# A change to a kernel

A Trainium2 kernel in raw Bass. Each change is traced through the code before it is run; then its result is given, and at the end why.

## The inputs

From the reference program:

~~~python
D_MODEL = 1024
BATCH = 1
SEQ = 1024
DEPTH = 1
CHUNK = 64
Q_BLOCK = 128
DIFF_HEADS = 4
DIFF_DH = 64
DIFF_QK_W = DIFF_HEADS * 2 * DIFF_DH
DIFF_V_W = DIFF_HEADS * 2 * DIFF_DH
GLA_HEADS = 4
GLA_DK = 64
GLA_DV = 128
GLA_QK_W = GLA_HEADS * GLA_DK
GLA_V_W = GLA_HEADS * GLA_DV
GLA_RANK = 16
GLA_GATE_NORM = 16.0
IN_WIDTHS = (DIFF_QK_W, DIFF_QK_W, DIFF_V_W,
             GLA_QK_W, GLA_QK_W, GLA_V_W, GLA_V_W, GLA_RANK,
             D_MODEL, D_MODEL)
IN_WIDTH = sum(IN_WIDTHS)
N_EXPERTS = 32
TOP_K = 4
D_FF = D_MODEL
SWIGLU_LIMIT = 7.0
SWIGLU_ALPHA = 1.702
MOE_BLOCK = 128
N_MOD = 6
EPS = 1e-6
kernel_name = 'hybrid_diffattn_gla_moe_block'
_drawn_inputs = setup_inputs
def setup_inputs(seed: int = 0) -> dict:
    key = jax.random.key(seed)
    ks = jax.random.split(key, 26)
    f32 = jnp.float32
    L, D, E, F = DEPTH, D_MODEL, N_EXPERTS, D_FF
    def nrm(k, shape, scale):
        return jax.random.normal(k, shape, f32) * scale
    return {
        'x': nrm(ks[0], (BATCH, SEQ, D), 1.0),
        'c': nrm(ks[1], (BATCH, D), 1.0),
        'w_ada': nrm(ks[2], (L, D, N_MOD * D), D ** -0.5),
        'b_ada': nrm(ks[3], (L, N_MOD * D), 0.02),
        'norm1_g': 1.0 + nrm(ks[4], (L, D), 0.1),
        'w_in': nrm(ks[5], (L, D, IN_WIDTH), D ** -0.5),
        'lambda_q1': nrm(ks[6], (L, DIFF_DH), 0.1),
        'lambda_k1': nrm(ks[7], (L, DIFF_DH), 0.1),
        'lambda_q2': nrm(ks[8], (L, DIFF_DH), 0.1),
        'lambda_k2': nrm(ks[9], (L, DIFF_DH), 0.1),
        'diff_norm_g': 1.0 + nrm(ks[10], (L, 2 * DIFF_DH), 0.1),
        'w_alpha_up': nrm(ks[11], (L, GLA_RANK, GLA_QK_W), GLA_RANK ** -0.5),
        'b_alpha': nrm(ks[12], (L, GLA_QK_W), 0.1),
        'gla_norm_g': 1.0 + nrm(ks[13], (L, GLA_DV), 0.1),
        'w_branch_diff': nrm(ks[14], (L, DIFF_V_W, D), DIFF_V_W ** -0.5),
        'w_branch_gla': nrm(ks[15], (L, GLA_V_W, D), GLA_V_W ** -0.5),
        'w_out': nrm(ks[16], (L, D, D), D ** -0.5),
        'norm2_g': 1.0 + nrm(ks[17], (L, D), 0.1),
        'w_router': nrm(ks[18], (L, D, E), D ** -0.5),
        'b_router': nrm(ks[19], (L, E), 0.01),
        'w_gate_up': nrm(ks[20], (L, E, D, 2 * F), D ** -0.5),
        'b_gate_up': nrm(ks[21], (L, E, 2 * F), 0.01),
        'w_down': nrm(ks[22], (L, E, F, D), F ** -0.5),
        'b_down': nrm(ks[23], (L, E, D), 0.01),
        'final_norm_g': 1.0 + nrm(ks[24], (D,), 0.1),
    }
def setup_inputs(seed=0):
    import zlib
    import numpy as np
    out = dict(_drawn_inputs(seed))
    spreads = {}
    factors = {'lambda_q1': 125.968,
     'lambda_k2': 142.472,
     'b_gate_up': 8.0,
     'b_down': 8.0,
     'lambda_k1': 5.047}
    for name, (base, spread) in spreads.items():
        noise = np.random.default_rng([zlib.crc32(name.encode()), seed]).standard_normal(out[name].shape)
        drawn = base * np.exp(spread * noise) if base else spread * noise
        out[name] = jnp.asarray(drawn.astype(out[name].dtype))
    for name, factor in factors.items():
        out[name] = (out[name] * factor).astype(out[name].dtype)
    return out
~~~

## The kernel

This version passes the check below. Parts that the changes do not touch are left out, as marked.

~~~python
import math
from contextlib import ExitStack
import concourse.bass as bass
from concourse import mybir
F32 = mybir.dt.float32
F32R = mybir.dt.float32r
I32 = mybir.dt.int32
U32 = mybir.dt.uint32
ALU = mybir.AluOpType
ACT = mybir.ActivationFunctionType
AX = mybir.AxisListType.X
P = 128
D = 1024
SEQ = 1024
KT = D // P
NT = SEQ // P
CHUNK = 64
HEADS = 4
DH = 64
DV = 128
RANK = 16
NE = 32
TOPK = 4
FF = 1024
# ... lines 25 to 29 left out
N = 512
SLOTS = 2
GROUP = SLOTS * P
SMALL_BLOCK = P // 2
MAX_ROUNDS = 62
LIST = SEQ
NO_ROW = 8191
LIST_WORDS = 3
CH = 4
FC = FF // CH
# ... lines 40 to 43 left out
def wait_apart(eng, sem, value):
    eng.wait_ge(sem, value)
    eng.sem_inc(PASSED[0], 1)
class Count:
    def __init__(self, eng, sem, base=0):
        self.eng, self.sem, self.base, self.n = eng, sem, base, 0
    def inc(self, ins):
        self.n += 1
        return ins.then_inc(self.sem, 1)
    def wait(self):
        self.eng.wait_ge(self.sem, self.base + self.n)
    def step(self, ins):
        self.inc(ins)
# ... lines 57 to 62 stand in the diff
    return pe.matmul(out, a[1], w[0], start=False, stop=last)
def phase_modulate(nc, m):
    sem, sb = m.sem, m.scoped
    HALF = KT // 2
    TURNED = 3
    RING = 6
    C_ROWS, VEC_ROWS = KT, 2 * KT
    SMALL = C_ROWS + VEC_ROWS + KT + 2
    G_COL = C_ROWS + VEC_ROWS
    with ExitStack() as ctx:
        small = sb(ctx, "small_rows", [SMALL, P], F32)
        cols = sb(ctx, "small_columns", [P, SMALL], F32)
# ... lines 75 to 79 left out
        sq = sb(ctx, "sq0", [P, D], F32)
        st = sb(ctx, "st0", [P, 3, NT], F32)
        vec = sb(ctx, "shift_scale", [P, 2, KT], F32)
        one = sb(ctx, "one_column", [P, 1], F32)
        pt = m.psum(ctx, "pt0", [P, TURNED, SEQ])
        pv = m.psum(ctx, "pv0", [P, 2, N])
        ps = pv[:, 1, P:P + SMALL]
# ... lines 87 to 95 left out
        summed = sem("m_summed")
# ... lines 97 to 109 left out
        block = ctx.enter_context(nc.Block())
# ... lines 111 to 120 left out
        def _(sp):
            for t in range(NT):
                sp.dma_start(xt[:, t], m.x[0, t * P:(t + 1) * P, :]).then_inc(x_in[t], 16)
            w = m.w_ada.rearrange("a r (v n) -> a r v n", n=D)
            for i in range(2 * KT):
                h, k = i // KT, i % KT
                if i >= RING:
                    last = i - RING
                    pe_uses, dve_uses = counts(last + 1)
                    if on_pe(last % KT):
                        sp.wait_ge(by_pe_used, pe_uses)
                    else:
                        sp.wait_ge(part_done, dve_uses)
                sp.dma_start(piece_of(i), w[0, k * P:(k + 1) * P, 0:2, h * N:(h + 1) * N]).then_inc(wada_in[i % RING], 16)
            load_w_in(m, sp, 0, ahead_in)
            sp.wait_ge(ahead_in, 16)
# ... lines 137 to 175 left out
        def _(pool):
            pool.memset(m.ident[:], 0.0).then_inc(const_done, 1)
            pool.wait_ge(const_done, 1)
            pool.affine_select(out=m.ident[:], in_=m.ident[:], compare_op=ALU.not_equal, fill=1.0, base=0,
                               pattern=[[-1, P]], channel_multiplier=1).then_inc(const_done, 1)
            pool.memset(m.eps[:], EPS).then_inc(const_done, 1)
            pool.memset(one[:], 1.0).then_inc(const_done, 1)
# ... lines 183 to 288 left out
    sem, sb = m.sem, m.scoped
# ... lines 290 to 297 left out
        ps = m.psum(ctx, "ps1", [P, 4, N])
# ... lines 299 to 314 left out
        block = ctx.enter_context(nc.Block())
# ... lines 316 to 323 left out
        def _(pool):
            for q in range(1, CHUNKS):
                if q >= 2:
                    pool.wait_ge(lo, (q - 1) * KT)
                load_w_in(m, pool, q, raw_in[q % 2])
# ... lines 329 to 444 left out
def phase_attention(nc, m):
    sem, sb = m.sem, m.scoped
    G = 4
# ... lines 448 to 454 left out
        bias = sb(ctx, "a_bias", [P, 2, SEQ], F32)
# ... lines 456 to 461 left out
        at = sb(ctx, "a_at", [P, SEQ], F32)
        aT = sb(ctx, "a_aT", [P, SEQ], F32)
        sq = sb(ctx, "a_sq", [P, DV], F32)
        kept = sb(ctx, "a_kept", [P, 2 * NT, DV], F32)
        nrm = sb(ctx, "a_nrm", [P, 3, 2 * NT], F32)
# ... lines 467 to 475 left out
        on = at[:].rearrange("p (b j n) -> p b j n", b=2, j=G)
# ... lines 477 to 480 left out
        once_in = sem("a_once_in")
# ... lines 482 to 488 left out
        biased = sem("a_biased")
# ... lines 490 to 497 left out
        sumsq = sem("a_sumsq")
        logd = sem("a_logd")
        rstd = sem("a_rstd")
        normed = sem("a_normed")
        turned_o = sem("a_turned_o")
        hi = sem("a_hi")
        lo = sem("a_lo")
# ... lines 505 to 513 left out
        block = ctx.enter_context(nc.Block())
# ... lines 515 to 843 left out
def phase_gla(nc, m):
    sem, sb = m.sem, m.scoped
    HALF = NT // 2
# ... lines 847 to 867 left out
        sq = sb(ctx, "g_sq", [P, 2, HEADS, DV], F32)
# ... lines 869 to 871 left out
        on = sb(ctx, "g_on", [P, 2, HEADS, DV], F32)
# ... lines 873 to 878 left out
        once_in = sem("g_once_in")
# ... lines 880 to 900 left out
        gated = sem("g_gated")
        summed = sem("g_summed")
        rooted = sem("g_rooted")
# ... lines 904 to 908 left out
        block = ctx.enter_context(nc.Block())
# ... lines 910 to 1009 left out
            def step(a, ab, t, tb, more):
                if t is not None:
                    within(t, tb)
                    between(t, tb, 0)
                if a is not None:
                    turn(a, ab)
                if t is not None:
                    between(t, tb, 1)
                if a is not None:
                    score(a, ab)
                if more:
                    sums(a + 1)
# ... lines 1022 to 1062 left out
            def step(a, ab, t, tb, more):
                if a is not None:
                    copy_turned(a, ab)
                if t is not None:
                    squares(t, tb)
                if more:
                    decay_exps(a + 1, 1 - ab, t is not None)
# ... lines 1070 to 1097 left out
            def scale(a, b):
                dve.wait_ge(tile_in[b], 8 * (a - b) + 16)
                dve.wait_ge(exp_done, a + 2)
                dve.scalar_tensor_tensor(out=qs[:, b, 0], in0=qk[:, b, 0], scalar=DH ** -0.5, in1=ex[:, 0], op0=ALU.mult, op1=ALU.mult).then_inc(scaled_done, 1)
                for j in range(2):
                    dve.tensor_tensor(qs[:, b, 1 + j], qk[:, b, 1], ex[:, 1 + j], ALU.mult).then_inc(scaled_done, 1)
# ... lines 1104 to 1112 left out
            def gate(t, b):
                dve.wait_ge(squared, t + 1)
                dve.wait_ge(v_in[b], 16 * (t - b) + 32)
                dve.tensor_tensor(kept[:, t].rearrange("p (b a) n -> p a b n", a=2), pO[:, :, 0:2],
                                  gr[:, b].rearrange("p (b a n) -> p a b n", b=2, a=2), ALU.mult).then_inc(gated, 1)
# ... lines 1118 to 1129 left out
            def step(a, ab, t, tb, more):
                if a is not None:
                    scale(a, ab)
                if t is not None:
                    update(t, tb, 0)
                    update(t, tb, 1)
                if a is not None:
                    mask(a, ab)
                if t is not None:
                    gate(t, tb)
                    sum_squares(t, tb)
# ... lines 1141 to 1154 left out
    sem, sb = m.sem, m.scoped
# ... lines 1156 to 1159 left out
        gate = sb(ctx, "gate_in", [P, 2, 2, SEQ], F32)
        tmp = sb(ctx, "merge_tmp", [P, 2, N], F32)
        mg = sb(ctx, "merge_out", [P, 2, N], F32)
        ps = m.psum(ctx, "ps3", [P, 2, 2, N])
# ... lines 1164 to 1169 left out
        summed = sem("b_summed")
# ... lines 1171 to 1174 left out
        block = ctx.enter_context(nc.Block())
# ... lines 1176 to 1210 left out
        def _(act):
            act.sem_inc(unit, 4)
            def weights(q, b):
                act.wait_ge(raw_in[b], 16 * (q - b) + 32)
                act.wait_ge(unit, 2 * q + 2)
                act.activation(wH[:, b].rearrange("p k n -> p (k n)"), raw[:, b].rearrange("p j k n -> p (j k n)"), ACT.Copy).then_inc(whi, 1)
            def rest(q, b):
                act.wait_ge(gate_in[b], 16 * (q - b) + 32)
                act.activation(gate[:, b], gate[:, b], ACT.Sigmoid).then_inc(gate_on, 1)
                for half in range(2):
                    u = 2 * q + half
                    act.wait_ge(summed, u + 1)
                    act.activation(m.mTH[:, bass.ds(q, 1), half * N:(half + 1) * N].rearrange("p a n -> p (a n)"), mg[:, half], ACT.Copy).then_inc(hi, 1)
            tiles_ahead(act, weights, rest)
# ... lines 1225 to 1245 left out
        def _(pe):
            pe.sem_inc(scaled, 4)
            def body(q, b):
                pe.wait_ge(wlo, q + 3)
                for half in range(2):
                    u = 2 * q + half
                    pe.wait_ge(scaled, 2 * u + 2)
                    cols = slice(half * N, (half + 1) * N)
                    for j, (oH, oL) in enumerate(((m.aTH, m.aTL), (m.gTH, m.gTL))):
                        for k in range(HEADS):
                            kk = j * HEADS + k
                            ins = three(pe, ps[:, half, j], (wH[:, b, kk], wL[:, b, kk]), (oH[:, k, cols], oL[:, k, cols]), k == 0, k == HEADS - 1)
                    ins.then_inc(unit, 1)
            tiles(pe, body)
def routing_tiles(m, ctx, name, rank_ps=None):
    r, sb, sem = Memory(), m.scoped, m.sem
# ... lines 1262 to 1266 left out
    r.hot = sb(ctx, name + "_hot", [P, 2, TOPK, NE], F32)
    r.mask = sb(ctx, name + "_mask", [P, 2, NE], F32)
    r.rank = sb(ctx, name + "_rank", [P, NE], F32)
    r.at = sb(ctx, name + "_at", [P, TOPK, NE], F32)
    r.slot = sb(ctx, name + "_slot", [P, 2, TOPK], F32)
    r.slotu = m.slotu
    r.wc = sb(ctx, name + "_wc", [P, 2, NE], F32)
    r.ps = m.psum(ctx, name + "_ps", [P, 4, P])
# ... lines 1275 to 1306 left out
        ins = dve.tensor_tensor(m.so_far[:, t], m.so_far[:, t - 1], r.mask[:, b], ALU.add)
    else:
        ins = dve.tensor_copy(m.so_far[:, t], r.mask[:, b])
# ... lines 1310 to 1323 left out
        ins = dve.scalar_tensor_tensor(out=r.wc[:, b], in0=r.hot[:, b, k], scalar=w[:, k:k + 1], in1=r.wc[:, b], op0=ALU.mult, op1=ALU.add)
# ... lines 1325 to 1337 left out
    v.step(dve.scalar_tensor_tensor(out=r.slot[:, b], in0=r.idf[:, b, 0:TOPK], scalar=float(LIST), in1=r.slot[:, b], op0=ALU.mult, op1=ALU.add))
# ... lines 1339 to 1367 left out
    sem, sb = m.sem, m.scoped
# ... lines 1369 to 1374 left out
        x2 = sb(ctx, "o_x2", [P, 2, D], F32)
        h2 = sb(ctx, "o_h2", [P, 2, D], F32)
        h2T = sb(ctx, "o_h2T", [P, D], F32)
        sq = sb(ctx, "o_sq", [P, D], F32)
        nrm = sb(ctx, "o_nrm", [P, NT, 4], F32)
        wr = sb(ctx, "o_wr", [P, KT, NE], F32)
        br = sb(ctx, "o_br", [P, NE], F32)
        ps = m.psum(ctx, "ps4", [P, 2, D])
# ... lines 1383 to 1395 left out
        once_in = sem("o_once_in")
# ... lines 1397 to 1402 left out
        added = sem("o_added")
        sumsq = sem("o_sumsq")
        rooted = sem("o_rooted")
        rstd = sem("o_rstd")
# ... lines 1407 to 1413 left out
        block = ctx.enter_context(nc.Block())
# ... lines 1415 to 1567 left out
    sem, sb = m.sem, m.scoped
# ... lines 1569 to 1602 left out
        block = ctx.enter_context(nc.Block())
        @block.sync
        def _(sp):
            for j in range(4):
                sp.dma_start(braw[j * NE:(j + 1) * NE], m.b_gate_up[0, :, (j // 2) * FF:(j // 2 + 1) * FF]).then_inc(bias_raw, 16)
            for c in range(2):
                for half in range(2):
                    load_gu(m, sp, 0, c, c, half, m.gu_in[c][half])
                load_dn(m, sp, 0, c, c, m.dn_in[c])
            sp.wait_ge(bias_up, 1)
            for j in range(2):
                sp.dma_start(m.hidden_bias[:, j * FF:(j + 1) * FF], braw[2 * j * NE:(2 * j + 1) * NE]).then_inc(bias_kept, 16)
            sp.wait_ge(bias_kept, 32)
# ... lines 1616 to 1637 left out
        def _(act):
            act.wait_ge(r.shifted, 1)
            act.activation(r.sh[:, LAST % 2], r.sh[:, LAST % 2], ACT.Exp).then_inc(r.exped, 1)
            act.wait_ge(bias_up, 1)
            act.activation(m.bias_hl[:], braw[:], ACT.Copy).then_inc(bias_hi, 1)
            for j in range(PIECES):
                act.wait_ge(m.gu_in[0][j // 2], 16)
                gu_high(act, m, 0, j)
        @block.tensor
        def _(pe):
            rank_tokens(pe, m, r, LAST, 0)
            pe.wait_ge(r.counted, 1)
            pe.matmul(pc[0:NE, 0:1], m.so_far[:, LAST], m.ones[:, 0:1], start=True, stop=True).then_inc(filled, 1)
            pe.wait_ge(cum_in, 1)
            pe.matmul(pw[0:NE, 0:2], m.below[0:NE, 0:NE], cnt[:, 2:4], start=True, stop=True)
            pe.matmul(pw[0:NE, 2:6], m.ones[0:NE, 0:NE], cnt[:, 2:6], start=True, stop=True).then_inc(cummed, 1)
            pe.wait_ge(rows_in, 1)
            for j in range(2):
                pe.matmul(ptab[0:1, j * ROWS:(j + 1) * ROWS], m.ones[0:NE, 0:1], rv[:, j], start=True, stop=True)
            pe.matmul(pe_of[:, 0:ROWS], m.ones[0:NE, :], rv[:, 0], start=True, stop=True).then_inc(rows_out, 1)
            turn_weights(pe, m, r, LAST, 0)
# ... lines 1659 to 1755 left out
def phase_experts(nc, m):
    sem, sb = m.sem, m.scoped
    KD = FC // P
    QG = 4
    with ExitStack() as ctx:
        gu_raw, dn_raw, bias, pick = m.gu_raw, m.dn_raw, m.gu_bias, m.pick
        gu_hi, gu_lo = m.gu_hi, m.gu_lo
        dn_hi = sb(ctx, "e_dn_hi", [P, 2, KD, D], F32R)
        dn_lo = sb(ctx, "e_dn_lo", [P, 2, KD, D], F32R)
        xg, rows = m.xg, m.rows
        xT = sb(ctx, "e_xT", [P, SLOTS, KT, P], F32)
# ... lines 1767 to 1770 left out
        a_hi = sb(ctx, "e_a_hi", [P, KD, P], F32R)
        a_lo = sb(ctx, "e_a_lo", [P, KD, P], F32R)
# ... lines 1773 to 1775 left out
        ys = sb(ctx, "e_y", [P, SLOTS, D], F32)
        warm = sb(ctx, "e_warm", [P, 1], F32)
        dest = sb(ctx, "e_dest", [P, 2, SLOTS, 2], I32)
        p_gu = m.psum(ctx, "e_pgu", [P, 2, 2, FC])
        p_dn = m.psum(ctx, "e_pdn", [P, SLOTS, D])
# ... lines 1781 to 1786 left out
        dn_lo_done = sem("e_dn_lo_done")
        hidden = sem("e_hidden")
        x_half_used = sem("e_x_half_used")
        with_bias = sem("e_with_bias")
# ... lines 1791 to 1797 left out
        a_lo_done = sem("e_a_lo_done")
# ... lines 1799 to 1805 left out
        dest_kept = sem("e_dest_kept")
        y_out = sem("e_y_out")
        low_out = sem("e_low_out")
        half_scattered = sem("e_half_scattered")
# ... lines 1810 to 1817 stand in the diff
        def expert_of(eng, r):
            return entry(eng, r, 0, NE - 1)
        def rounds(eng, body):
            def count(j, least, top):
                return eng.value_load(m.rounds[0:1, j:j + 1], min_val=least, max_val=top)
            n, later, both = count(0, 2, MAX_ROUNDS), count(1, 1, MAX_ROUNDS - 1), count(2, 1, MAX_ROUNDS)
# ... lines 1824 to 1842 left out
        def kept(eng, value):
            return value if isinstance(value, int) else eng.snap(value)
        @block.sync
        def _(sp):
            def gu(e, c, b, half):
                load_gu(m, sp, e, c, b, half, gu_in[b][half])
            def dn(e, c, b):
# ... lines 1850 to 1855 stand in the diff
                wait_apart(sp, gu_lo_done, (half + 1) * QG // 2)
                gu(0, 2, 0, half)
            def body(r, U, two, final=False):
                here = expert_of(sp, r)
# ... lines 1860 to 1865 stand in the diff
                    for half in range(2):
                        wait_apart(sp, gu_lo_done, QG * q4 + QG * (c + 1) + (half + 1) * QG // 2)
                        if c == 0 or not final:
                            gu(here if c == 0 else there, (c + 3) % CH, (c + 1) % 2, half)
                        else:
                            sp.sem_inc(gu_in[(c + 1) % 2][half], 16)
                    wait_apart(sp, dn_lo_done, KD * q4 + KD * (c + 1))
                    if c < 2 or not final:
# ... lines 1874 to 1879 stand in the diff
            n = sp.value_load(m.rounds[0:1, 0:1], min_val=1, max_val=MAX_ROUNDS)
            end = sp.value_load(m.rounds[0:1, 1:2], min_val=0, max_val=MAX_ROUNDS)
            with sp.Fori(0, end) as r:
                U = sp.snap(entry(sp, r, 3, 4 * (MAX_ROUNDS * SLOTS)))
                two = entry(sp, r, 2, 1)
                with sp.If(two > 0):
# ... lines 1886 to 1888 left out
            U = sp.snap(entry(sp, end, 3, 4 * (MAX_ROUNDS * SLOTS)))
            two = entry(sp, end, 2, 1)
            with sp.If(two > 0):
                body(end, U, True, True)
# ... lines 1893 to 1903 stand in the diff
            for b in range(2):
# ... lines 1905 to 1910 stand in the diff
                at = entry(pool, r, 1, NE * LIST - P)
                load_rows(m, pool, at)
            def gather(s):
                gather_rows(pool, m, s)
            def choose(r):
                for g in range(2):
                    rows_ = slice(g * 2 * NE, (g + 1) * 2 * NE)
                    pool.tensor_copy(pick[rows_, g], m.pick_of[rows_, bass.ds(r, 1)].to_broadcast([2 * NE, P])).then_inc(picked, 1)
            def add_rows(s, part, done):
                pool.indirect_dma_start(out=m.y_sum[:, :], out_offset=bass.IndirectOffsetOnAxis(ap=dest[0:part.stop - part.start, 0, s, 0:1].bitcast(U32), axis=0),
                                        in_=ys[part, s], in_offset=None, compute_op=ALU.add).then_inc(done, 16)
            def scatter(blocks, r):
                wait_apart(pool, y_out, blocks + 2)
                add_rows(0, slice(0, P), scattered)
                wait_apart(pool, scattered, 16 * r + 16)
            def scatter_halves(blocks, halves):
                wait_apart(pool, y_out, blocks + 2)
# ... lines 1928 to 1931 left out
                pool.sem_inc(pair_ready, 16)
            pool.sem_inc(pair_ready, 16)
# ... lines 1934 to 1938 left out
            pool.tensor_copy(dest[:, 1], rows[:, :, 1:3]).then_inc(dest_kept, 1)
            wait_apart(pool, dest_kept, 1)
            fetch(1)
            def body(r, U, two, first):
                B = kept(pool, U // 4)
# ... lines 1944 to 1950 left out
                pool.tensor_copy(dest[:, 0], dest[:, 1]).then_inc(dest_kept, 1)
# ... lines 1952 to 1954 left out
                wait_apart(pool, dest_kept, 2 * r + 2)
                pool.tensor_copy(dest[:, 1], rows[:, :, 1:3]).then_inc(dest_kept, 1)
                wait_apart(pool, dest_kept, 2 * r + 3)
                fetch(r + 2)
                wait_apart(pool, pick_used, r + 1)
                choose(r + 1)
                wait_apart(pool, picked, 2 * r + 4)
# ... lines 1962 to 1969 stand in the diff
            wait_apart(pool, rows_in, 32 * n + 64)
        @block.tensor
        def _(pe):
# ... lines 1973 to 1975 left out
            pe.sem_inc(y_out, 2)
            def turn_x(r, i):
# ... lines 1978 to 1981 left out
                for k in range(4):
                    kk = 4 * (i % 2) + k
                    ins = pe.transpose(p_xt[:, k * P:(k + 1) * P], xg[:, 1 - i // 2, kk * P:(kk + 1) * P], m.ident[:])
                ins.then_inc(x_turned, 1)
            def turn_a(n):
                pe.wait_ge(activated, n + 2)
                pe.wait_ge(a_lo_done, n + 1)
# ... lines 1989 to 1991 left out
            def both(out, a, w, first, last):
                pe.matmul(out, a, w[0], start=first, stop=False)
                return pe.matmul(out, a, w[1], start=False, stop=last)
            def down(n, q, blocks, c, s):
                pe.wait_ge(a_lo_done, n + 2)
                pe.wait_ge(dn_lo_done, KD * q + KD)
                if c == 0:
                    pe.wait_ge(y_out, blocks - s)
                for half in range(2):
                    cols = slice(half * N, (half + 1) * N)
                    for k in range(KD):
                        w = (dn_hi[:, c % 2, k, cols], dn_lo[:, c % 2, k, cols])
                        begin, end = c == 0 and k == 0, c == CH - 1 and k == KD - 1
                        if s:
                            ins = both(p_dn[:, s, cols], a_hi[:, k], w, begin, end)
                        else:
                            ins = three(pe, p_dn[:, s, cols], (a_hi[:, k], a_lo[:, k]), w, begin, end)
                ins.then_inc(dn_done, 1)
            for i in range(4):
# ... lines 2011 to 2013 left out
                for k in range(4):
                    kk = 4 * half + k
                    ins = pe.transpose(p_dn[:, s, kk * P:(kk + 1) * P], xg[:, s, kk * P:(kk + 1) * P], m.ident[:])
                ins.then_inc(x_turned, 1)
            def body(r, U, two, first):
                B = kept(pe, U // 4)
                q4 = kept(pe, 4 * r)
                ahead = two or first
                for l, c, s, last, (pc, ps) in units(two):
# ... lines 2023 to 2028 left out
                    for k in range(KT):
# ... lines 2030 to 2037 left out
                        if k == KT // 2 and by_pe(two, c, s):
                            if l == 0:
                                pe.wait_ge(picked, 2 * r + 2)
                            to = TOP if s else slice(0, P)
# ... lines 2042 to 2050 left out
                        if c == CH - 1 and last and k == KT // 2 - 1:
                            ins.then_inc(x_half_used, 1)
                    ins.then_inc(hidden, 1)
                    if l or not first:
                        down(n - 1, q4 + (pc if l else -1), B + 2, pc, ps)
                    if s == 0 and c in (1, 2):
# ... lines 2057 to 2063 stand in the diff
                b = c % 2
                if j % 2 == 0:
                    act.wait_ge(gu_in[b][j // 2], 32 * r + 16 * (c // 2) + 16)
                gu_high(act, m, b, j)
            def dn_piece(r, c, j):
# ... lines 2069 to 2071 left out
                act.activation(dn_hi[:, b, j], dn_raw[:, b, j], ACT.Copy).then_inc(dn_hi_done, 1)
            def stage_x(r, i):
                count = 4 * r + i
                act.wait_ge(x_turned, count + 1)
                act.activation(xT[:, 1 - i // 2, 4 * (i % 2):4 * (i % 2) + 4].rearrange("p k n -> p (k n)"), p_xt[:], ACT.Copy).then_inc(xT_done, 1)
            def spill(n, parity):
                act.wait_ge(hidden, n + 3)
                act.wait_ge(with_bias, n + 1)
                act.activation(low[:], p_gu[BOTTOM, parity], ACT.Copy).then_inc(low_out, 1)
            def swish(n, parity, on_pe, s=0):
                if s:
                    act.wait_ge(with_bias, n + 3)
                    act.activation(sg[TOP], gb[TOP, 0], ACT.Gelu_apprx_sigmoid).then_inc(swished, 1)
                elif on_pe:
                    act.wait_ge(hidden, n + 3)
                    act.wait_ge(activated, n + 1)
                    act.activation(sg[:], p_gu[:, parity, 0], ACT.Gelu_apprx_sigmoid).then_inc(swished, 1)
# ... lines 2089 to 2108 left out
            def evacuate(n, s, done, count, kept):
                act.wait_ge(dn_done, n + 3)
                if done is not None:
                    act.wait_ge(done, count)
                act.wait_ge(dest_kept, kept)
                act.activation(ys[:, s], p_dn[:, s], ACT.Copy, scale=dest[:, 0, s, 1:2].bitcast(F32)).then_inc(y_out, 1)
# ... lines 2115 to 2153 left out
            def body(r, U, two, first):
# ... lines 2155 to 2208 left out
                        stage_x(r + 1, 2 * c - 2)
                if two:
# ... lines 2211 to 2217 stand in the diff
                b = c % 2
                dve.wait_ge(gu_hi_done, count + 1)
                gu_low(dve, m, b, j)
            def dn_piece(count, c, j):
                b = c % 2
                dve.wait_ge(dn_hi_done, count + 1)
                dve.tensor_tensor(dn_lo[:, b, j], dn_raw[:, b, j], dn_hi[:, b, j].bitcast(F32), ALU.subtract).then_inc(dn_lo_done, 1)
            def with_biases(n, c, parity, r):
                dve.wait_ge(hidden, n + 3)
                dve.wait_ge(bias_in[c % 2], r * 32 + (16 * (c // 2) + 32) if c % 2 else r * 16 + 32)
                dve.tensor_tensor(gb[:], p_gu[:, parity], bias[:, c % 2], ALU.add).then_inc(with_bias, 1)
                dve.wait_ge(with_bias, n + 3)
                dve.tensor_scalar(gb[:, 1], gb[:, 1], 1.0 - LIMIT, 1.0 + LIMIT, ALU.max, ALU.min).then_inc(up_clamped, 1)
            def with_low(n, parity):
                dve.wait_ge(low_out, n + 1)
                dve.tensor_tensor(gb[TOP], p_gu[TOP, parity], low[:], ALU.add).then_inc(with_bias, 1)
                dve.wait_ge(with_bias, n + 3)
                dve.tensor_scalar(gb[TOP, 1], gb[TOP, 1], 1.0 - LIMIT, 1.0 + LIMIT, ALU.max, ALU.min).then_inc(up_clamped, 1)
            def activate(n, parity, on_pe, s=0):
# ... lines 2237 to 2241 left out
                if on_pe:
                    dve.tensor_scalar(gb[:, 1], p_gu[:, parity, 1], 1.0 - LIMIT, 1.0 + LIMIT, ALU.max, ALU.min).then_inc(up_clamped, 1)
# ... lines 2244 to 2285 left out
            def body(r, U, two, first):
                if not (two or first):
                    return single(r, U)
                for l, c, s, last, (pc, ps) in units(two):
# ... lines 2290 to 2315 left out
                    if (c, s) == (CH - 1, 0):
                        low_x(r + 1, 0)
                        if not by_pe(two, c, s):
                            with_biases(n, c, l % 2, r)
                        low_x(r + 1, 1)
                        activate(n, l % 2, by_pe(two, c, s))
                    while todo:
# ... lines 2323 to 2403 stand in the diff
    with ExitStack() as ctx:
        m = Memory()
        m.x, m.c_, m.w_ada, m.b_ada, m.norm1_g, m.w_in = x, c, w_ada, b_ada, norm1_g, w_in
# ... lines 2407 to 2410 left out
        m.w_down, m.b_down, m.final_g, m.out = w_down, b_down, final_norm_g, out
        def dram(name, shape, dt=F32):
# ... lines 2413 to 2417 left out
        m.x2 = dram("residual", [SEQ, D])
# ... lines 2419 to 2421 left out
        m.y_sum = dram("expert_sum", [SEQ + P, D])
        PASSED[:] = [nc.alloc_semaphore("passed")]
        phase_sems = []
        def sem(name):
            phase_sems.append(nc.alloc_semaphore(name))
            return phase_sems[-1]
        def end_phase():
            nc.clear_and_free_semaphores(phase_sems)
            phase_sems.clear()
            nc.all_engine_barrier()
        m.sem = sem
        m.scoped = lambda c, name, shape, dt: c.enter_context(nc.sbuf_tensor(name, shape, dt))
        m.psum = lambda c, name, shape: c.enter_context(nc.psum_tensor(name, shape, F32))
        sb = lambda name, shape, dt: m.scoped(ctx, name, shape, dt)
        m.gate2 = sb("gate2", [P, D], F32)
        m.ident = sb("ident", [P, P], F32)
        m.eps = sb("eps", [P, 1], F32)
        m.cols = sb("norm_cols", [P, 2], F32)
        m.csil = sb("silu_c", [P, KT], F32)
        m.wcT = sb("weights_transposed", [NE, NT, P], F32)
        m.table = sb("rounds", [1, MAX_ROUNDS + 2, 4], I32)
        m.rounds = sb("round_count", [1, 6], I32)
        vectors = ExitStack()
        m.mod = m.scoped(vectors, "mod", [P, 3 * D], F32)
        with ExitStack() as merged:
            with ExitStack() as scope:
                with ExitStack() as normed:
# ... lines 2449 to 2456 left out
                    scope.enter_context(nc.sbuf_tensor("right_pad", [P, 24], F32, side="right"))
                    m.aTH = scope.enter_context(nc.sbuf_tensor("aT_hi", [P, HEADS, SEQ], F32R, side="right"))
# ... lines 2459 to 2474 left out
            def right(name, shape, dt):
                return routing.enter_context(nc.sbuf_tensor(name, shape, dt, side="right"))
# ... lines 2477 to 2482 left out
            m.ones = right("ones", [P, P], F32)
            phase_out(nc, m)
# ... lines 2485 to 2499 stand in the diff
            m.dn_in = kept[4:6]
            m.gathered = kept[6:6 + SLOTS]
            m.rows_in, m.scattered, m.gu_hi_done, m.gu_lo_done = kept[8:12]
            phase_route(nc, m)
# ... lines 2504 to 2515 stand in the diff
def laid_out(name, a):
    if name == "w_gate_up":
        a = a.reshape(1, NE, 2, KT // 2, P, 2, CH, FC).transpose(0, 1, 6, 2, 4, 3, 5, 7)
    if name == "w_down":
        a = a.reshape(1, NE, CH, FC // P, P, D).transpose(0, 1, 2, 4, 3, 5)
# ... lines 2521 to 2536 left out
~~~

## The check

Each version is built for the chip and then run in the instruction-level simulator with its race detector on. The run must end, and the outputs must be finite and agree with the reference within bounds. A version can fail by a data race, a semaphore race, a deadlock, NaN or inf, wrong values, a read of memory that it has not written, or a refusal by the build. The simulator fills memory that was never written with NaN and refuses most reads of bytes that still belong to an earlier tile. The race detector takes semaphore waits and drains, with what follows from them, as order. Queue order serves between TensorE's matmuls and transposes, except in the row-tile case below; on another engine it does not order a compute instruction's write after an earlier compute instruction's read, whatever the distance. It also counts as data races, when nothing orders them, two engines on one PSUM bank and 32-partition quadrant, reads included; two matmuls from different row tiles of one tiling mode into one bank and quadrant; and two Pool instructions in which different Q7 cores both read or both write the same 16 partitions, the cores being counted from each operand's start partition. A wait on an engine's compute instruction covers its earlier compute instructions. Most reads of SBUF or PSUM bytes last written under another tensor's name are refused, padding included.

## Change 1, to the kernel above

~~~diff
--- before.py
+++ after.py
@@ -57,6 +57,8 @@
         self.wait()
 class Memory:
     pass
+def next_offset(nc):
+    return -(-nc.sbuf_base // 32) * 32
 def three(pe, out, a, w, first, last):
     pe.matmul(out, a[0], w[0], start=first, stop=False)
     pe.matmul(out, a[0], w[1], start=False, stop=False)
@@ -1810,8 +1812,8 @@
         pair_scattered = sem("e_pair_scattered")
         pair_ready = sem("e_pair_ready")
         TOP, BOTTOM = slice(0, SMALL_BLOCK), slice(SMALL_BLOCK, P)
-        once_in = sem("e_once_in")
         scattered = m.scattered
+        ct = combine_tiles(nc, m, ctx, p_gu, p_dn, xT, ys)
         block = ctx.enter_context(nc.Block())
         def entry(eng, r, j, top):
             return eng.value_load(m.table[0:1, bass.ds(r, 1), j:j + 1].rearrange("p a b -> p (a b)"), min_val=0, max_val=top)
@@ -1850,6 +1852,14 @@
                 load_dn(m, sp, e, c, b, dn_in[b])
             def bs(e, c, b):
                 load_bias(m, sp, e, c, b, bias_in[b])
+            both = sp.value_load(m.rounds[0:1, 2:3], min_val=1, max_val=MAX_ROUNDS)
+            pairs_from = sp.value_load(m.rounds[0:1, 5:6], min_val=0, max_val=16)
+            def first_sums(r):
+                wait_apart(sp, scattered, 16 * r + 16)
+                wait_apart(sp, pair_ready, 16 * both + pairs_from)
+                sp.dma_start(ct.bd, m.b_down[0]).then_inc(ct.bd_in, 16)
+                for t in range(4):
+                    sp.dma_start(ct.y[t], m.y_sum[t * P:(t + 1) * P, :]).then_inc(ct.y_in[t], 16)
             for b in range(2):
                 sp.sem_inc(bias_in[b], 16)
             for half in range(2):
@@ -1860,6 +1870,8 @@
                 there = None if final else expert_of(sp, r + 1)
                 q4 = sp.snap(4 * r)
                 for c in range(CH):
+                    if final and not two and c == CH - 1:
+                        first_sums(r)
                     if two and c < CH - 1:
                         wait_apart(sp, with_bias, U + 2 * c + 2)
                         bs(here, c + 1, (c + 1) % 2)
@@ -1874,6 +1886,8 @@
                         dn(here if c < 2 else there, (c + 2) % CH, c % 2)
                     else:
                         sp.sem_inc(dn_in[c % 2], 16)
+                if two and final:
+                    first_sums(r)
                 if not two:
                     sp.sem_inc(bias_in[0], 16)
                     sp.sem_inc(bias_in[1], 32)
@@ -1893,11 +1907,14 @@
             with sp.Else():
                 body(end, U, False, True)
             wait_apart(sp, gu_lo_done, 16 * n + 4)
-            sp.dma_start(m.c_bd, m.b_down[0]).then_inc(once_in, 16)
-            sp.dma_start(m.c_gf, m.final_g.rearrange("(a d) -> a d", a=1).to_broadcast([P, D])).then_inc(once_in, 16)
-            for t in range(2):
-                sp.dma_start(m.c_x2[:, t], m.x2[t * P:(t + 1) * P, :]).then_inc(once_in, 16)
-            wait_apart(sp, once_in, 64)
+            for t in range(4):
+                sp.dma_start(ct.x2[t], m.x2[t * P:(t + 1) * P, :]).then_inc(ct.x2_in[t], 16)
+            units_done = sp.value_load(m.rounds[0:1, 4:5], min_val=4, max_val=4 * MAX_ROUNDS)
+            wait_apart(sp, with_bias, 4 * end + units_done + 2)
+            sp.dma_start(ct.gf, m.final_g.rearrange("(a d) -> a d", a=1).to_broadcast([P, D])).then_inc(ct.gf_in, 16)
+            for t in range(4, NT):
+                sp.dma_start(ct.y[t], m.y_sum[t * P:(t + 1) * P, :]).then_inc(ct.y_in[t], 16)
+                sp.dma_start(ct.x2[t], m.x2[t * P:(t + 1) * P, :]).then_inc(ct.x2_in[t], 16)
             for half in range(2):
                 wait_apart(sp, gu_in[0][half], 32 * n + 32)
                 wait_apart(sp, gu_in[1][half], 32 * n + 16)
@@ -1905,6 +1922,7 @@
                 wait_apart(sp, dn_in[b], 32 * n + 16)
             wait_apart(sp, bias_in[0], 16 * n + 16)
             wait_apart(sp, bias_in[1], 32 * n + 16)
+            combine_sync(sp, m, ct)
         @block.gpsimd
         def _(pool):
             def fetch(r):
@@ -1962,8 +1980,7 @@
                 if two:
                     scatter_halves(B + 1, 16 if first else pool.snap(16 * r + halves_from))
             total, n = rounds(pool, body)
-            B = pool.snap(total // 4)
-            scatter(B, n)
+            combine_pool(pool, m, ct, dest, dn_lo_done, 8 * n)
             both = pool.value_load(m.rounds[0:1, 2:3], min_val=1, max_val=MAX_ROUNDS)
             wait_apart(pool, gathered[0], 16 * n + 16)
             wait_apart(pool, gathered[1], 16 * both + 16)
@@ -2057,7 +2074,16 @@
                         turn_x(r + 1, 2 * c - 2 if ahead else c + 1)
             total, n = rounds(pe, body)
             turn_a(total - 1)
-            down(total - 1, 4 * n - 1, 0, CH - 1, 0)
+            pe.wait_ge(a_lo_done, total + 1)
+            pe.wait_ge(dn_lo_done, KD * (4 * n - 1) + KD)
+            for half in range(2):
+                cols = slice(half * N, (half + 1) * N)
+                for kk in range(KD):
+                    w = (dn_hi[:, 1, kk, cols], dn_lo[:, 1, kk, cols])
+                    ins = three(pe, p_dn[:, 0, cols], (a_hi[:, kk], a_lo[:, kk]), w, False, kk == KD - 1)
+                ins.then_inc(ct.last_half, 1)
+            pe.wait_ge(y_out, total // 4 + 1)
+            combine_tensor(pe, m, ct)
         @block.scalar
         def _(act):
             def gu_piece(r, c, j):
@@ -2211,7 +2237,8 @@
                     evacuate(n - 1, 1, None if first else pair_ready, 0 if first else act.snap(16 * r + doubled_from), 2 * r + 2)
             total, n = rounds(act, body)
             high_a(total - 1)
-            evacuate(total - 1, 0, scattered, 16 * n, 2 * n)
+            act.activation(warm[:], m.eps[:], ACT.Sqrt)
+            combine_scalar(act, m, ct)
         @block.vector
         def _(dve):
             def gu_piece(count, c, j):
@@ -2323,81 +2350,161 @@
                         piece()
             total, n = rounds(dve, body)
             low_a(total - 1)
-def phase_combine(nc, m):
-    sem, sb = m.sem, m.scoped
-    with ExitStack() as ctx:
-        y = sb(ctx, "c_y", [P, 2, D], F32)
-        bd, gf, x2 = m.c_bd, m.c_gf, m.c_x2
-        acc = sb(ctx, "c_acc", [P, 2, D], F32)
-        res = sb(ctx, "c_res", [P, 2, D], F32)
-        sq = sb(ctx, "c_sq", [P, D], F32)
-        nrm = sb(ctx, "c_nrm", [P, NT, 4], F32)
-        ps = m.psum(ctx, "ps7", [P, 2, D])
-        y_in = [sem(f"c_y_in{i}") for i in range(2)]
-        biased = sem("c_biased")
-        summed = sem("c_summed")
-        gated = sem("c_gated")
-        x3 = sem("c_x3")
-        sumsq = sem("c_sumsq")
-        rooted = sem("c_rooted")
-        rstd = sem("c_rstd")
-        done = sem("c_done")
-        out_done = [sem(f"c_out{i}") for i in range(2)]
-        block = ctx.enter_context(nc.Block())
-        @block.sync
-        def _(sp):
-            for t in range(NT):
-                b = t % 2
-                if t >= 2:
-                    sp.wait_ge(x3, t - 1)
-                sp.dma_start(y[:, b], m.y_sum[t * P:(t + 1) * P, :]).then_inc(y_in[b], 16)
-                if t >= 2:
-                    sp.dma_start(x2[:, b], m.x2[t * P:(t + 1) * P, :]).then_inc(y_in[b], 16)
-        @block.tensor
-        def _(pe):
-            for t in range(NT):
-                if t >= 2:
-                    pe.wait_ge(summed, t - 1)
-                for half in range(2):
-                    cols = slice(half * N, (half + 1) * N)
-                    ins = pe.matmul(ps[:, t % 2, cols], m.wcT[:, t], bd[:, cols], start=True, stop=True)
-                ins.then_inc(biased, 1)
-        @block.vector
-        def _(dve):
-            def scale(t):
-                b = t % 2
-                dve.wait_ge(rooted, t + 1)
-                dve.reciprocal(nrm[:, t, 2:3], nrm[:, t, 1:2]).then_inc(rstd, 1)
-                dve.wait_ge(rstd, t + 1)
-                if t >= 2:
-                    dve.wait_ge(out_done[b], 16 * (t // 2))
-                dve.scalar_tensor_tensor(out=res[:, b], in0=acc[:, b], scalar=nrm[:, t, 2:3], in1=gf, op0=ALU.mult, op1=ALU.mult).then_inc(done, 1)
-            for t in range(NT):
-                b = t % 2
-                dve.wait_ge(y_in[b], 32 * (t // 2) + 16)
-                dve.wait_ge(biased, t + 1)
-                if t >= 2:
-                    dve.wait_ge(done, t - 1)
-                dve.tensor_tensor(acc[:, b], y[:, b], ps[:, b], ALU.add).then_inc(summed, 1)
-                dve.wait_ge(summed, t + 1)
-                dve.tensor_tensor(acc[:, b], acc[:, b], m.gate2[:], ALU.mult).then_inc(gated, 1)
-                dve.wait_ge(gated, t + 1)
-                dve.tensor_tensor(acc[:, b], acc[:, b], x2[:, b], ALU.add).then_inc(x3, 1)
-                if t:
-                    scale(t - 1)
-            scale(NT - 1)
-        @block.scalar
-        def _(act):
-            for t in range(NT):
-                b = t % 2
-                act.wait_ge(x3, t + 1)
-                act.activation(sq[:], acc[:, b], ACT.Square, accum_out=nrm[:, t, 0:1]).then_inc(sumsq, 1)
-                act.wait_ge(sumsq, t + 1)
-                act.activation(nrm[:, t, 1:2], nrm[:, t, 0:1], ACT.Sqrt, scale=1.0 / D, bias=m.eps[:, 0:1]).then_inc(rooted, 1)
-                act.wait_ge(done, t + 1)
-                act.dma_start(m.out[0, t * P:(t + 1) * P, :], res[:, b]).then_inc(out_done[b], 16)
-            for b in range(2):
-                act.wait_ge(out_done[b], 16 * (NT // 2))
+            dve.wait_ge(scattered, 16 * n)
+            dve.wait_ge(dest_kept, 2 * n)
+            combine_vector(dve, m, ct, dest[:, 0, 0, 1:2].bitcast(F32))
+def combine_tiles(nc, m, ctx, p_gu, p_dn, junk, ys):
+    k, sem = Memory(), m.sem
+    HALF_GU, HALF_DN = KT * 2 * FC * 4, FC // P * D * 4
+    gu0, gu1 = m.raw_at, m.raw_at + HALF_GU
+    dn0, dn1 = m.raw_at + 2 * HALF_GU, m.raw_at + 2 * HALF_GU + HALF_DN
+    def over(name, shape, dt, at):
+        return nc.alloc_sbuf_tensor_at(name, shape, dt, offset=at)
+    y_early = over("c_y_early", [P, 4, D], F32, gu1)
+    y_late = over("c_y_late", [P, 4, D], F32, m.gu_hi_at)
+    x2_early = over("c_x2_early", [P, 4, D], F32, gu0)
+    x2_late = over("c_x2_late", [P, 4, D], F32, m.gu_lo_at)
+    k.y = [y_early[:, t] for t in range(4)] + [y_late[:, t] for t in range(4)]
+    k.x2 = [x2_early[:, t] for t in range(4)] + [x2_late[:, t] for t in range(4)]
+    k.bd = over("c_bias_rows", [NE, D], F32, dn0)[:]
+    k.gf = over("c_final_g", [P, D], F32, m.gu_bias_at)[:]
+    k.wc3 = over("c_weight_parts", [3 * NE, NT, P], F32R, dn0 + 4 * D)
+    k.bd3 = over("c_bias_parts", [3 * NE, D], F32R, dn1)
+    k.hot = over("c_token_rows", [P, NT, P], F32R, dn1 + 4 * D)
+    k.y_hi = over("c_y_hi", [P, D], F32R, m.gu_hi_at + HALF_GU)
+    k.y_lo = over("c_y_lo", [P, D], F32R, m.gu_hi_at + HALF_GU + 4 * D)
+    k.placei = m.scoped(ctx, "c_place", [P, P], I32)
+    k.place = k.placei[:].bitcast(F32)
+    k.to = m.scoped(ctx, "c_to", [P, 1], F32)
+    k.nrm = m.scoped(ctx, "c_nrm", [P, NT, 4], F32)
+    k.last = ys[:, 0]
+    k.junk = junk[:, 0].rearrange("p k n -> p (k n)")
+    k.ps = [p_gu[:].rearrange("p b g n -> p (b g n)"), p_dn[:, 1], p_dn[:, 0]]
+    k.y_in = [sem(f"c_y_in{i}") for i in range(NT)]
+    k.x2_in = [sem(f"c_x2_in{i}") for i in range(NT)]
+    k.bd_in = sem("c_bd_in")
+    k.gf_in = sem("c_gf_in")
+    k.pooled = sem("c_pooled")
+    k.hot_done = sem("c_hot_done")
+    k.bd_done = sem("c_bd_done")
+    k.last_half = sem("c_last_half")
+    k.last_gated = sem("c_last_gated")
+    k.last_hi = sem("c_last_hi")
+    k.last_lo = sem("c_last_lo")
+    k.gated = sem("c_gated")
+    k.added = sem("c_added")
+    k.x3 = sem("c_x3")
+    k.sumsq = sem("c_sumsq")
+    k.rooted = sem("c_rooted")
+    k.rstd = sem("c_rstd")
+    k.done = sem("c_done")
+    k.out_done = sem("c_out_done")
+    return k
+def combine_sync(sp, m, k):
+    for t in range(NT):
+        sp.wait_ge(k.done, t + 1)
+        sp.dma_start(m.out[0, t * P:(t + 1) * P, :], k.y[t]).then_inc(k.out_done, 16)
+    sp.wait_ge(k.out_done, 16 * NT)
+def combine_pool(pool, m, k, dest, dn_lo_done, dn_count):
+    c = Count(pool, k.pooled)
+    wc = m.wcT[:].rearrange("p t n -> p (t n)")
+    parts = [k.wc3[j * NE:(j + 1) * NE].rearrange("p t n -> p (t n)") for j in range(3)]
+    c.inc(pool.iota(k.placei[:], [[1, P]], base=0, channel_multiplier=0))
+    c.inc(pool.tensor_copy(k.to[:], dest[:, 0, 0, 0:1]))
+    wait_apart(pool, dn_lo_done, dn_count - 2)
+    c.inc(pool.tensor_copy(parts[0], wc))
+    c.inc(pool.tensor_copy(parts[2], wc))
+    c.wait()
+    c.inc(pool.tensor_copy(k.place, k.placei[:]))
+    c.step(pool.tensor_tensor(parts[1], wc, parts[0].bitcast(F32), ALU.subtract))
+    wait_apart(pool, k.bd_in, 16)
+    c.step(pool.tensor_tensor(k.bd, k.bd, m.gate2[0:NE], ALU.mult))
+    wait_apart(pool, dn_lo_done, dn_count)
+    c.inc(pool.tensor_copy(k.bd3[0:NE], k.bd))
+    c.step(pool.tensor_copy(k.bd3[NE:2 * NE], k.bd))
+    pool.tensor_tensor(k.bd3[2 * NE:3 * NE], k.bd, k.bd3[0:NE].bitcast(F32), ALU.subtract).then_inc(k.bd_done, 1)
+    for t in range(NT):
+        pool.tensor_scalar(k.hot[:, t], k.place, float(t * P), k.to[:, 0:1], ALU.add, ALU.is_equal).then_inc(k.hot_done, 1)
+def combine_tensor(pe, m, k):
+    def residual(t):
+        pe.wait_ge(k.x2_in[t], 16)
+        if t == 2:
+            pe.wait_ge(k.last_gated, 2)
+        if t >= 3:
+            pe.wait_ge(k.x3, t - 2)
+        for half in range(2):
+            cols = slice(half * N, (half + 1) * N)
+            pe.matmul(k.ps[t % 3][:, cols], m.ident[:], k.x2[t][:, cols], start=True, stop=False)
+    def bias(t):
+        pe.wait_ge(k.bd_done, 1)
+        for half in range(2):
+            cols = slice(half * N, (half + 1) * N)
+            pe.matmul(k.ps[t % 3][:, cols], k.wc3[:, t], k.bd3[:, cols], start=False, stop=False)
+    def last_block(t):
+        pe.wait_ge(k.hot_done, t + 1)
+        for half in range(2):
+            cols = slice(half * N, (half + 1) * N)
+            pe.wait_ge(k.last_hi, half + 1)
+            pe.matmul(k.ps[t % 3][:, cols], k.hot[:, t], k.y_hi[:, cols], start=False, stop=False)
+            pe.wait_ge(k.last_lo, half + 1)
+            ins = pe.matmul(k.ps[t % 3][:, cols], k.hot[:, t], k.y_lo[:, cols], start=False, stop=True)
+        ins.then_inc(k.added, 1)
+    for t in range(2):
+        residual(t)
+        bias(t)
+    for t in range(2):
+        last_block(t)
+    for t in range(2, NT):
+        residual(t)
+        bias(t)
+        last_block(t)
+def combine_scalar(act, m, k):
+    for half in range(2):
+        cols = slice(half * N, (half + 1) * N)
+        act.wait_ge(k.last_gated, half + 1)
+        act.activation(k.y_hi[:, cols], k.last[:, cols], ACT.Copy).then_inc(k.last_hi, 1)
+    for t in range(NT):
+        act.wait_ge(k.x3, t + 1)
+        act.activation(k.junk, k.y[t], ACT.Square, accum_out=k.nrm[:, t, 0:1]).then_inc(k.sumsq, 1)
+        act.wait_ge(k.sumsq, t + 1)
+        act.activation(k.nrm[:, t, 1:2], k.nrm[:, t, 0:1], ACT.Sqrt, scale=1.0 / D, bias=m.eps[:, 0:1]).then_inc(k.rooted, 1)
+def combine_vector(dve, m, k, weight):
+    def gate(t):
+        dve.wait_ge(k.y_in[t], 16)
+        dve.tensor_tensor(k.y[t], k.y[t], m.gate2[:], ALU.mult).then_inc(k.gated, 1)
+    def last_gate(half):
+        cols = slice(half * N, (half + 1) * N)
+        dve.wait_ge(k.last_half, half + 1)
+        dve.scalar_tensor_tensor(out=k.last[:, cols], in0=k.ps[2][:, cols], scalar=weight, in1=m.gate2[:, cols], op0=ALU.mult, op1=ALU.mult).then_inc(k.last_gated, 1)
+    def last_low(half):
+        cols = slice(half * N, (half + 1) * N)
+        dve.wait_ge(k.last_hi, half + 1)
+        dve.tensor_tensor(k.y_lo[:, cols], k.last[:, cols], k.y_hi[:, cols].bitcast(F32), ALU.subtract).then_inc(k.last_lo, 1)
+    def add(t):
+        dve.wait_ge(k.gated, t + 1)
+        dve.wait_ge(k.added, t + 1)
+        dve.tensor_tensor(k.y[t], k.y[t], k.ps[t % 3], ALU.add).then_inc(k.x3, 1)
+    def scale(t):
+        dve.wait_ge(k.rooted, t + 1)
+        dve.reciprocal(k.nrm[:, t, 2:3], k.nrm[:, t, 1:2]).then_inc(k.rstd, 1)
+        dve.wait_ge(k.rstd, t + 1)
+        if t == 0:
+            dve.wait_ge(k.gf_in, 16)
+        dve.scalar_tensor_tensor(out=k.y[t], in0=k.y[t], scalar=k.nrm[:, t, 2:3], in1=k.gf, op0=ALU.mult, op1=ALU.mult).then_inc(k.done, 1)
+    gate(0)
+    last_gate(0)
+    gate(1)
+    last_gate(1)
+    last_low(0)
+    last_low(1)
+    gate(2)
+    for t in range(NT):
+        add(t)
+        if t + 3 < NT:
+            gate(t + 3)
+        if t:
+            scale(t - 1)
+    scale(NT - 1)
 def build(nc, x, c, w_ada, b_ada, norm1_g, w_in, lambda_q1, lambda_k1, lambda_q2, lambda_k2, diff_norm_g, w_alpha_up, b_alpha,
           gla_norm_g, w_branch_diff, w_branch_gla, w_out, norm2_g, w_router, b_router, w_gate_up, b_gate_up, w_down, b_down,
           final_norm_g, out):
@@ -2485,15 +2592,19 @@
             end_phase()
         vectors.close()
         with ExitStack() as raw:
+            m.raw_at = next_offset(nc)
             m.gu_raw = m.scoped(raw, "gu_raw", [P, 2, KT, 2, FC], F32)
             m.dn_raw = m.scoped(raw, "dn_raw", [P, 2, FC // P, D], F32)
+            m.gu_bias_at = next_offset(nc)
             m.gu_bias = m.scoped(raw, "gu_bias", [P, 2, 2, FC], F32)
             m.bias_hl = m.scoped(raw, "bias_hi_lo", [P, FF], F32R)
             m.pick_of = m.scoped(raw, "round_expert", [P, 64], F32)
             m.pick = m.scoped(raw, "picked_rows", [P, 2, P], F32R)
             m.xg = m.scoped(raw, "e_xg", [P, SLOTS, D], F32)
             m.rows = m.scoped(raw, "e_rows", [P, SLOTS, LIST_WORDS], I32)
+            m.gu_hi_at = next_offset(nc)
             m.gu_hi = m.scoped(raw, "e_gu_hi", [P, 2, KT, 2 * FC], F32R)
+            m.gu_lo_at = next_offset(nc)
             m.gu_lo = m.scoped(raw, "e_gu_lo", [P, 2, KT, 2 * FC], F32R)
             kept = [nc.alloc_semaphore(f"e_kept{i}") for i in range(12)]
             m.gu_in = [kept[0:2], kept[2:4]]
@@ -2504,12 +2615,7 @@
             end_phase()
             phase_sems.extend(kept)
             routing.close()
-            flat = m.gu_raw[:].rearrange("p b k g n -> p (b k g n)")
-            m.c_bd, m.c_gf = flat[0:NE, 0:D], flat[:, D:2 * D]
-            m.c_x2 = flat[:, 2 * D:4 * D].rearrange("p (t n) -> p t n", t=2)
             phase_experts(nc, m)
-            end_phase()
-            phase_combine(nc, m)
 _INS = ["x", "c", "w_ada", "b_ada", "norm1_g", "w_in", "lambda_q1", "lambda_k1", "lambda_q2", "lambda_k2", "diff_norm_g",
         "w_alpha_up", "b_alpha", "gla_norm_g", "w_branch_diff", "w_branch_gla", "w_out", "norm2_g", "w_router", "b_router",
         "w_gate_up", "b_gate_up", "w_down", "b_down", "final_norm_g"]
~~~

### Trace

1. Hunks in order.
- `next_offset`: SBUF base rounded up to 32 bytes.
- `once_in` goes; `combine_tiles` adds aliases over `gu_raw`, `dn_raw`, `gu_hi`, `gu_lo`, `gu_bias`, three small tiles and 31 semaphores.
- SP: `first_sums` loads `ct.bd` and `ct.y[0:4]` in the final round, waiting on `scattered` and `pair_ready`.
- SP tail: loads `x2`, `gf` and the late `y`/`x2`, then `combine_sync`.
- Pool: the last `scatter` becomes `combine_pool`.
- PE: the last `down` is inlined with `last_half`, then a `y_out` wait and `combine_tensor` on `p_gu`, `p_dn[:, 1]`, `p_dn[:, 0]`.
- ACT: the last `evacuate` becomes a `warm` Sqrt and `combine_scalar`.
- DVE: waits on `scattered` and `dest_kept`, then `combine_vector`.
- `phase_combine` and one `end_phase` go; four offsets are recorded.

2. Do the aliases fit? `HALF_GU` = 8·2·256·4 = 16384 bytes, the size of a [P, 4, 1024] fp32 tile. `HALF_DN` = 2·1024·4 = 8192. `bd` (4096) and `wc3` (8·128·4 = 4096) fill `dn0`; `bd3` and `hot` fill `dn1`. `gu_bias` is 2·2·256·4 = 4096, equal to `gf`. `y_hi` and `y_lo` take 8192 bytes of the second half of `gu_hi`. No two aliases overlap, and new space is about 650 bytes.

3. Is `gu1` free when `y_early` lands? With r = n−1 and c = 2, SP waits `gu_lo_done` ≥ 16r+12+4 = 16r+16. At four pieces per chunk this is chunk 3, which sits in b = 1. `first_sums` comes at c = 3 or after the loop, so that wait precedes it. The count ends at `16 * n + 4`, one extra chunk 0 in b = 0. The ACT/DVE bodies that schedule the pieces are left out; the printed count shows no later read of `gu1`.

4. The other SP overwrites. `bd` goes to `dn0`: the c = 2 wait is `dn_lo_done` ≥ 8r+6, chunk 2 in b = 0, and the final round only does `sem_inc(dn_in...)` for c ≥ 2. `x2_early` (`gu0`), `y_late` (`gu_hi` half 0) and `x2_late` (`gu_lo` half 0) follow `wait_apart(sp, gu_lo_done, 16 * n + 4)`. That is the extra chunk's low split, which itself waits on `gu_hi_done`. `gf` follows `with_bias` ≥ `4 * end + units_done + 2`; the line filling `rounds[4]` is left out, so this value cannot be formed.

5. Is `y_sum` complete, and can `first_sums` block? It waits `scattered` ≥ 16r+16 = 16n. The removed `evacuate(total - 1, 0, scattered, 16 * n, 2 * n)` waited for the same value before the last scatter, so it is reached within the rounds. What SP holds back at c = 3 is only `sem_inc` on `gu_in`, `dn_in` and `bias_in`. The printed `scatter` needs `y_out` for the previous block, which does not hang on those. The meaning of `pairs_from` is left out. The t = 4..7 loads come later on SP, behind the same waits.

6. Removed waits. The last `dn_done` increment served only the removed `evacuate`, and the last `y_out` only the removed `scatter`. The inlined matmuls keep both waits of `down` with n = total−1 (`a_lo_done` ≥ total+1, `dn_lo_done` ≥ 8n). For c = 3 the buffer is `c % 2` = 1, which matches `dn_hi[:, 1]`.

7. Pool order. `wc3` is written after `dn_lo_done` ≥ 8n−2, chunk 2 finished. `bd3` and `hot` follow 8n. `c.wait()` stands before `place` is converted and before `parts[0]` is read. The `c.step` after `parts[1]` covers `place` and `to`. The `c.step` on `bd3[NE:2 * NE]` covers `bd3[0:NE]` before the subtraction reads it. `dest[:, 0]` was last written at `dest_kept` = 2r+2, and Pool itself waited 2r+3. The Trainium skill, GPSIMD Engine Reference, warns that consecutive Pool instructions do not order the Q7 cores. Here every shared read (`wc`, `k.bd`, `place`, `gate2[0:NE]`) starts at partition 0, so the same cores meet the same rows. The unordered writes `bd3[64:96]` and `hot` share partitions but have disjoint bytes, `dn1` against `dn1 + 4096`.

8. Legality on Pool. No operand is in PSUM. Both inputs of each `tensor_tensor` start at partition 0, with outputs at 32 and 64. On a partition-shifted F32R output, and on `is_equal` with a pointer scalar on Pool, the Trainium skill does not say. This stays open as a build risk.

9. PSUM. Each `k.ps` is 1024 fp32, two banks, one per half.
- t = 0, `p_gu`: PE has waited `a_lo_done` ≥ total+1, which follows the activation that last read it.
- t = 1, `p_dn[:, 1]`: `y_out` starts at 2, and all blocks but the last give 2 + total/4 − 1 = `total // 4 + 1`, exactly the wait.
- t = 2, `p_dn[:, 0]`: waits `last_gated` ≥ 2.
- t = 3 waits `x3` ≥ 1, `add(0)`; t = 7 waits `x3` ≥ 5, `add(4)`, the last reader of `ps[1]`.
`last_gate(0)` reads the first bank while PE writes the second. The Trainium skill, PSUM — Partial Sum Buffer, says a first matmul clears the bits of its own bank only. Each bank gets one `start=True`, so groups 0 and 1 stay open side by side unharmed.

10. Names and first reads. `y`, `x2`, `bd` and `gf` are DMA-written under their new names and waited on (`y_in`, `x2_in`, `bd_in`, `gf_in`). All 96 rows of `wc3` and `bd3` are written, and `bd_done` covers the earlier Pool writes. `y_hi` and `y_lo` overwrite chunk 3's `gu_hi` only after `last_half`, a PE increment later than those reads. `k.last` is `ys[:, 0]`, written after `scattered` ≥ 16n. `junk` over `xT` follows `x3`, which covers earlier DVE reads. `warm` reads only `eps`.

11. DVE/ACT/SP chain. The gates run 0, 1, 2, then t+3, so `gated` ≥ t+1 names `gate(t)`. `add(0)` needs `added` ≥ 1, which needs `last_lo` ≥ 2, issued earlier on DVE. `scale(t)` overwrites `y[t]` after `rooted`, hence after the Square read. `gate(4)` needs the late loads, and SP issues them before `combine_sync`. `out_done` is shared but only its full 128 is waited on. No cycle appears.

12. Values. The old form was (y + wc·bd)·gate2 + x2. The new form is y·gate2 + x2 + wc·(bd·gate2) + the last block. Rows [hi, lo, hi] of `wc3` meet [hi, hi, lo] of `bd3`, the three-term product. `hot[p, t, j]` is 1 where j + 128t equals the row's token, which reproduces the scatter; destinations ≥ 1024 match nothing. `weight` is the scale that `evacuate` used.

13. Weighing. No printed line gives a certain fault. Possible ones, by order met: a build refusal of the new Pool forms (step 8), then a wrong `with_bias` or `pair_ready` target from unseen table entries (steps 4, 5), then a race on an alias. The riskiest new access is the `y_early` DMA over `gu1` inside the final round, closed by the c = 2 `wait_apart(sp, gu_lo_done, ...)` at 16r+16. The version is expected to pass.

Verdict before the run: it passes the check (chance of passing: 60 in 100).

### Result

The version failed with a data race.

~~~text
RaceCondition: Serialization hazard (Pool instruction with Q7 core 4 writing SBUF partitions 64-79 then Pool instruction with Q7 core 0 writing SBUF partitions 64-79): the earlier instruction is Pool instruction #517 and engine Pool is only synchronized with Pool instructions through #515 when the current instruction issues; two Q7 cores both reading, or both writing, the same 16 SBUF partitions at the same time can corrupt data and hang the Pool engine (seen on trn2 hardware). Make the Pool engine wait for the earlier instruction's completion before it issues the current one.
Earlier instruction:
I-9424 :  PL TensorCopy out=[dt.float32@c_to_set:[[1, 128], [1, 1]]] in=[dt.int32@e_dest_set:[[8, 128], [1, 1]]]  update:S[c_pooled]++1
Current instruction:
I-9432 :  PL TensorCopy out=[dt.float32r@c_weight_parts_8206_set+65536:[[1024, 32], [1, 1024]]] in=[dt.float32@weights_transposed_set:[[1024, 32], [1, 1024]]]  update:S[c_pooled]++1
~~~

## Trying a fix

The copy into `k.to` spans 128 partitions, so Q7 core 4 writes 64-79. The refused instruction is the copy into `parts[2]`, at `c_weight_parts` offset 65536 = 64·1024: it starts at partition 64, so core 0 writes 64-79. Pool has waited only through #515 and the copy into `k.to` is #517; `c.wait()` comes after `parts[2]`. The new `combine_pool` set this off. Step 7 compared reads and bytes, but partitions written by different cores matter. The same slip stands twice more: the `k.place` copy (core 2 on 32-47) before `parts[1]` (core 0 there), and `bd3[2 * NE:3 * NE]` (core 0 on 64-79) before `hot` (core 4 there). Each pair needs a completion wait between its writers; moving the parts would break the product's row order.

~~~diff
--- before.py
+++ after.py
@@ -2411,10 +2411,10 @@
     parts = [k.wc3[j * NE:(j + 1) * NE].rearrange("p t n -> p (t n)") for j in range(3)]
     c.inc(pool.iota(k.placei[:], [[1, P]], base=0, channel_multiplier=0))
-    c.inc(pool.tensor_copy(k.to[:], dest[:, 0, 0, 0:1]))
+    c.step(pool.tensor_copy(k.to[:], dest[:, 0, 0, 0:1]))
     wait_apart(pool, dn_lo_done, dn_count - 2)
     c.inc(pool.tensor_copy(parts[0], wc))
     c.inc(pool.tensor_copy(parts[2], wc))
     c.wait()
-    c.inc(pool.tensor_copy(k.place, k.placei[:]))
+    c.step(pool.tensor_copy(k.place, k.placei[:]))
     c.step(pool.tensor_tensor(parts[1], wc, parts[0].bitcast(F32), ALU.subtract))
     wait_apart(pool, k.bd_in, 16)
@@ -2424,4 +2424,5 @@
     c.step(pool.tensor_copy(k.bd3[NE:2 * NE], k.bd))
     pool.tensor_tensor(k.bd3[2 * NE:3 * NE], k.bd, k.bd3[0:NE].bitcast(F32), ALU.subtract).then_inc(k.bd_done, 1)
+    pool.wait_ge(k.bd_done, 1)
     for t in range(NT):
         pool.tensor_scalar(k.hot[:, t], k.place, float(t * P), k.to[:, 0:1], ALU.add, ALU.is_equal).then_inc(k.hot_done, 1)
~~~

The first `step` waits for count 2, covering the iota and the copy into `k.to`; the second waits for 5 before `parts[1]`; the `bd_done` wait covers the last bias part before `hot`. All reads in `combine_pool` start at partition 0, so they pair the same cores. Each wait names increments Pool has already issued, so no deadlock arises and the totals stay unchanged. The remaining risk is a hidden fault later, in the alias reuse or in targets that rest on left-out table entries. Chance of passing: 74 in 100.

The patched version ran through, but was refused by a rule of the check.

~~~text
negative_wait: it waits on a semaphore against a negative constant, or a register that may be negative, for which a chip waits for ever: leave such a wait out: ['Pool_tmp_9428']
~~~

### A second try, on top of the first

The first try cured the race: the patched version ran through. A fault that the race hid now shows, untouched by that patch: a Pool wait whose bound may be negative. `Pool_tmp_9428` names a temporary of Pool. Likely it belongs to `wait_apart(pool, dn_lo_done, dn_count - 2)`, which stands in the code between the instructions that the first message numbered I-9424 and I-9432. `combine_pool` is called with `8 * n`, so the bound is 8n − 2. It is at least 14 for the two rounds that `count(0, 2, MAX_ROUNDS)` promises, but the check evidently holds no such lower bound for the register, and n = 0 would give −2. The other printed Pool bounds after `rounds` only multiply and add. The repair can supply a bound without a subtraction; `dn_count` is one, and it covers chunk 2 as well.

~~~diff
--- before.py
+++ after.py
@@ -2412,5 +2412,5 @@
     c.inc(pool.iota(k.placei[:], [[1, P]], base=0, channel_multiplier=0))
     c.step(pool.tensor_copy(k.to[:], dest[:, 0, 0, 0:1]))
-    wait_apart(pool, dn_lo_done, dn_count - 2)
+    wait_apart(pool, dn_lo_done, dn_count)
     c.inc(pool.tensor_copy(parts[0], wc))
     c.inc(pool.tensor_copy(parts[2], wc))
~~~

The bound becomes 8n, which cannot be negative for a count, and it orders `wc3` after a superset of what 8n − 2 covered. Pool already waited for 8n further down, and nothing that raises `dn_lo_done` that far needs the Pool work between the two waits, so no cycle should form; the later wait is merely repeated. The risk left is that the named register belongs to another Pool wait on a left-out line. Chance of passing: 91 in 100.

The patched version passed the check.

The run confirms both causes and that the register was the 8n − 2 bound; the patched version was not run on a chip. The added waits between the Pool writers cure the race. The second patch removes a refusal, not a fault that a chip would have met: with the floor of 2 in `count(0, 2, MAX_ROUNDS)`, 8n − 2 is at least 14. Why the check did not derive that floor is not shown; part of `rounds` is left out. The second patch also adds more order than needed: `wc3` used to wait for chunk 2 and now waits for chunk 3 as well, which gives up that overlap, and the later 8n wait is redundant. No run tested the second `step` or the `bd_done` wait alone.

## Why change 1 failed

The check's description decides the first fault: different Q7 cores may not write the same 16 partitions without order, whatever the bytes. Before the change, the printed copy that starts at partition 64, in `choose`, was followed by a `picked` wait. The message says that the overlap can corrupt data and hang Pool on trn2.

The second message gives the other rule: the check refuses a wait on a register that may be negative, because on a negative bound a chip waits for ever.

The trace in hindsight. Step 7 went wrong. It checked read-after-write and shared reads, then cleared the writes with: "The unordered writes `bd3[64:96]` and `hot` share partitions but have disjoint bytes". It assumed that only overlapping bytes conflict. It never compared the writes that start at partition 0, the `iota` included, with those of `parts[2]` and `parts[1]`. The slice `k.wc3[j * NE:(j + 1) * NE]`, written with `c.inc` ahead of `c.wait()`, showed the reported pair. The `iota` against `parts[2]` is one more pair, which the first `step` covers.

Step 7 also took "`dn_lo_done` ≥ 8n−2" as it stood and never asked for its lower bound. The check could not rule out a negative value there, and its refusal came to light only with the first patched version.

Step 8's build risk did not occur; the build accepted those forms. Its "with outputs at 32 and 64" leaves out the `tensor_tensor` into `k.bd`, whose output starts at partition 0. Step 13's "No printed line gives a certain fault" is false. Step 1's count of semaphores should read 33, not 31.

To carry over. When a change adds Pool instructions whose operands start at different partitions, compute for each pair without a completion wait between them which core (counted from the start partition) reads or writes each group of 16 partitions. Disjoint bytes do not close such a pair. The pair is a hazard where different cores both read, or both write, one group. Where a wait's bound subtracts from a register, check that the range the check can derive keeps the result from going negative.
